# A change to a kernel

A Trainium2 kernel in raw Bass. Each change is traced through the code before it is run; then its result is given, and at the end why.

## The inputs

From the reference program:

~~~python
D_MODEL = 1024
BATCH = 1
SEQ = 1024
DEPTH = 1
DEC_BATCH = 1
DEC_SEQ = 32
PAST_LEN = 256
CHUNK = 64
GLA_HEADS = 4
GLA_DK = 128
GLA_DV = 128
GLA_RANK = 16
GLA_TAU = 16.0
SWA_HEADS = 8
SWA_KV_HEADS = 2
SWA_GROUP = SWA_HEADS // SWA_KV_HEADS
SWA_HD = 64
WINDOW = 128
SWA_BAND = WINDOW // CHUNK
ROPE_DIM = SWA_HD // 4
ROPE_THETA = 500000.0
MEM_TOKENS = 256
MEM_HEADS = 4
MEM_HD = 128
D_FF = 2816
CONV_W = 3
N_BRANCH = 3
ALPHA = (2 * DEPTH) ** 0.25
BETA = (8 * DEPTH) ** -0.25
LN_EPS = 1e-5
IN_SIZES = (GLA_HEADS * GLA_DK, GLA_HEADS * GLA_DK, GLA_HEADS * GLA_DV, GLA_HEADS * GLA_DV, GLA_RANK,
            SWA_HEADS * SWA_HD, SWA_KV_HEADS * SWA_HD, SWA_KV_HEADS * SWA_HD,
            MEM_HEADS * MEM_HD, N_BRANCH * D_MODEL)
IN_COLS = sum(IN_SIZES)
SPLIT_AT = tuple(int(c) for c in np.cumsum(IN_SIZES)[:-1])
kernel_name = "hybrid_gla_swa_mem_convffn_step"
_drawn_inputs = setup_inputs
def setup_inputs(seed: int = 0) -> dict:
    key = jax.random.key(seed)
    ks = iter(jax.random.split(key, 32))
    def nrm(shape, scale):
        return jax.random.normal(next(ks), shape, jnp.float32) * scale
    L, D, F = DEPTH, D_MODEL, D_FF
    return {
        "x_prompt": nrm((BATCH, SEQ, D), 1.0),
        "x_sample": nrm((DEC_BATCH, DEC_SEQ, D), 1.0),
        "cache_swa_k": nrm((L, DEC_BATCH, WINDOW, SWA_KV_HEADS, SWA_HD), 1.0),
        "cache_swa_v": nrm((L, DEC_BATCH, WINDOW, SWA_KV_HEADS, SWA_HD), 1.0),
        "state_gla": nrm((L, DEC_BATCH, GLA_HEADS, GLA_DK, GLA_DV), 1.0),
        "cache_mem_k": nrm((L, DEC_BATCH, MEM_TOKENS, MEM_HEADS, MEM_HD), 1.0),
        "cache_mem_v": nrm((L, DEC_BATCH, MEM_TOKENS, MEM_HEADS, MEM_HD), 1.0),
        "cache_ffn_conv": nrm((L, DEC_BATCH, CONV_W - 1, 2 * F), 1.0),
        "mem_prompt": nrm((BATCH, MEM_TOKENS, D), 1.0),
        "ln1_g": 1.0 + nrm((L, D), 0.02),
        "ln1_b": nrm((L, D), 0.02),
        "ln2_g": 1.0 + nrm((L, D), 0.02),
        "ln2_b": nrm((L, D), 0.02),
        "w_in": nrm((L, D, IN_COLS), D ** -0.5),
        "b_gate": nrm((L, N_BRANCH * D), 0.02),
        "w_gla_a2": nrm((L, GLA_RANK, GLA_HEADS * GLA_DK), GLA_RANK ** -0.5),
        "b_gla_a": nrm((L, GLA_HEADS * GLA_DK), 0.1),
        "gla_norm_g": 1.0 + nrm((L, GLA_DV), 0.02),
        "swa_sinks": nrm((L, SWA_HEADS), 0.5),
        "w_mem_kv": nrm((L, D, 2 * MEM_HEADS * MEM_HD), D ** -0.5),
        "w_br_gla": nrm((L, GLA_HEADS * GLA_DV, D), (GLA_HEADS * GLA_DV) ** -0.5),
        "w_br_swa": nrm((L, SWA_HEADS * SWA_HD, D), (SWA_HEADS * SWA_HD) ** -0.5),
        "w_br_mem": nrm((L, MEM_HEADS * MEM_HD, D), (MEM_HEADS * MEM_HD) ** -0.5),
        "w_o": nrm((L, D, D), D ** -0.5 * BETA),
        "w_up": nrm((L, D, 2 * F), D ** -0.5),
        "conv_w": nrm((L, CONV_W, 2 * F), CONV_W ** -0.5),
        "conv_b": nrm((L, 2 * F), 0.02),
        "w_down": nrm((L, F, D), F ** -0.5 * BETA),
    }
def setup_inputs(seed=0):
    import zlib
    import numpy as np
    out = dict(_drawn_inputs(seed))
    spreads = {}
    factors = {'ln1_g': 2.713,
     'ln1_b': 2.78,
     'ln2_g': 22.515,
     'ln2_b': 23.098,
     'b_gate': 8.0,
     'gla_norm_g': 24.195,
     'swa_sinks': 200.0,
     'conv_b': 6.538,
     'cache_mem_k': 3.519,
     'w_br_swa': 8.0}
    for name, (base, spread) in spreads.items():
        noise = np.random.default_rng([zlib.crc32(name.encode()), seed]).standard_normal(out[name].shape)
        drawn = base * np.exp(spread * noise) if base else spread * noise
        out[name] = __import__('jax').numpy.asarray(drawn.astype(out[name].dtype))
    for name, factor in factors.items():
        out[name] = (out[name] * factor).astype(out[name].dtype)
    return out
~~~

## The kernel

This version passes the check below. Parts that the changes do not touch are left out, as marked.

~~~python
from contextlib import ExitStack
import numpy as np
import concourse.bass as bass
from concourse import mybir
F32 = mybir.dt.float32
F32R = mybir.dt.float32r
I32 = mybir.dt.int32
ALU = mybir.AluOpType
ACT = mybir.ActivationFunctionType
AX_X = mybir.AxisListType.X
P = 128
D = 1024
# ... lines 13 to 93 left out
class Semaphores:
    def __init__(self, sem):
# ... lines 96 to 100 left out
        self.rows_turned, self.x_hi_done, self.x_lo_done = map(sem, ("rows_turned", "x_hi_done", "x_lo_done"))
# ... lines 102 to 135 left out
        self.x_summed, self.a_summed, self.kept = map(sem, ("x_summed", "a_summed", "kept"))
# ... lines 137 to 147 left out
def program(nc, I, O, ctx):
# ... lines 149 to 281 left out
    ln_b = n.take("ln_b", [P, D], F32)
    x_free = at("x_free", [P, 2 * KD, TT], F32, offset=X_AT)
    x_free_r = at("x_free_r", [P, 2 * KD, TT], F32R, offset=X_AT)
    def block_of(t, row, col):
        return t[:, 4 * row:4 * row + 4, 256 * col:256 * col + 256]
    PLACE_HI = ((0, 0), (1, 0), (2, 0), (0, 2), (2, 2), (0, 3), (3, 0))
    PLACE_LO = ((0, 1), (1, 1), (2, 1), (1, 2), (3, 2), (1, 3), (3, 1))
    f = Arena(nc, Z_AT, Z_BYTES)
    xs_hi, xs_lo, xs_sum = ([[block_of(t, *place) for place in places]] for t, places in
                            ((x_free_r, PLACE_HI), (x_free_r, PLACE_LO), (x_free, PLACE_LO)))
    second = {}
    for j in (3, 1, 2, 4, 5, 6, 0):
        if j == 6:
            snap = f.take("snap", [P, 2, 2 * 265], F32)
        second[j] = (f.take(f"xs_hi{j}", [P, 4, HALF[1]], F32R), f.at, f.take(f"xs_lo{j}", [P, 4, HALF[1]], F32R))
    xs_hi.append([second[j][0][:, :, :] for j in range(NA)])
    xs_lo.append([second[j][2][:, :, :] for j in range(NA)])
    xs_sum.append([at(f"xs_sum{j}", [P, 4, HALF[1]], F32, offset=second[j][1])[:, :, :] for j in range(NA)])
    A_AT = [R_AT + 8192 + 4096 * j if j < 4 else ROWS_AT + 4096 * (1, 2, 0)[j - 4] for j in range(NA)]
    a_hi = [at(f"a_hi{j}", [P, 4, P], F32R, offset=A_AT[j]) for j in range(NA)]
    a_lo = [at(f"a_lo{j}", [P, 4, P], F32R, offset=A_AT[j] + 2048) for j in range(NA)]
    snap_u = at("snap_u", [P, 2 * 265], F32, offset=LNB_AT)
    a_sum = [f.take("a_sum0", [P, 4, P], F32)[:, :, :], at("a_sum1", [P, 4, P], F32, offset=align(LNB_AT + 2 * 265 * 4))[:, :, :]]
    assert align(LNB_AT + 2 * 265 * 4) + 2048 <= B_AT + B_BYTES
    a_sum_first = [a_sum[0], block_of(x_free, 2, 3)[:, :, 0:P]]
    snap_u_first = block_of(x_free, 3, 3)[:, 0, :]
    def raw4(par, half, i):
        if par:
            return block_of(x_free, 2 + half, 3)[:, :, i * P:(i + 1) * P]
        return w_raw[half][:, 4 * i:4 * i + 4, :]
    f1 = Arena(nc, B_AT, KD * TF * 4)
    u = [[f1.take(f"u{i}{j}", [P, GAP + TF], F32) for j in range(2)] for i in range(2)]
    conv = [f1.take(f"conv{j}", [P, TF], F32) for j in range(2)]
    tails = f1.take("tails", [P, 4, NF * 2], F32)
    tails_T = [f1.take(f"tails_T{i}", [88, P], F32) for i in range(2)]
    h_raw = [f1.take(f"h_raw{i}", [P, 2, DW], F32) for i in range(2)]
    h_hi = [at(f"h_hi{i}", [P, NF, DW], F32R, offset=(Z_AT, X_AT + KD * TT * 4)[i]) for i in range(2)]
    h_lo = [at(f"h_lo{i}", [P, NF, DW], F32R, offset=(X_AT, Z_AT + NF * DW * 4)[i]) for i in range(2)]
    fm = [at(f"fm{i}", [P, KD, DW], F32, offset=B_AT + KD * DW * 4 * i) for i in range(2)]
    y_late = [at(f"y_late{i}", [P, D], F32, offset=X_AT + KD * TT * 4 + 4096 * i) for i in range(6)]
    y_rows = [rows[0], rows[1], rows[0]] + y_late
    psum = ctx.enter_context(nc.psum_tensor("banks", [P, 8, 512], F32))
    bank = lambda b: psum[:, b, :]
    bank4 = lambda b: psum[:, b, :].rearrange("p (h c) -> p h c", h=4)
    pair8 = lambda b: psum[:, b:b + 2, :].rearrange("p b (h c) -> p (b h) c", c=P)
    gates = nc.dram_tensor("gates_scratch", (3 * KD, P, TT), F32, kind="Internal").ap()
    x1_keep = nc.dram_tensor("x1_keep", (P, KD, TF), F32, kind="Internal").ap()
    h_keep = nc.dram_tensor("h_keep", (P, NF, TF), F32, kind="Internal").ap()
    w_in = I["w_in"].rearrange("l (k p) c -> p (l k) c", p=P)
    w_kv = I["w_mem_kv"].rearrange("l (k p) c -> p (l k) c", p=P)
    w_up = I["w_up"].rearrange("l (k p) c -> p (l k) c", p=P)
    w_o = I["w_o"].rearrange("l (k p) c -> p (l k) c", p=P)
    w_down = I["w_down"].rearrange("l (f p) c -> p (l f) c", p=P)
    w_br_mem = I["w_br_mem"].rearrange("l (k p) c -> p (l k) c", p=P)
    w_br_gla = I["w_br_gla"].rearrange("l (k p) c -> p (l k) c", p=P)
    w_br_swa = I["w_br_swa"].rearrange("l (g k p) c -> g p (l k) c", g=2, p=64)
    ATT_CHUNKS = (0, 1, 8, 9, 2, 3, 4, 5, 6, 7)
    ROPE_CHUNKS = (0, 1, 8, 2, 3)
    BRANCHES = (2, 0, 1)
    PS_GA, PS_GATE_A, PS_ATT, PS_MEM, PS_GATE_B, PS_END = 48, 51, 99, 129, 133, 157
    q = Semaphores(sem)
    w_landed = [sem(f"w_landed{i}") for i in range(2)]
    x_landed = [sem(f"x_landed{i}") for i in range(6)]
    gate_stored = [sem(f"gate_stored{i}") for i in range(3)]
    gate_landed = [sem(f"gate_landed{i}") for i in range(2)]
    y_stored, y_first = sem("y_stored"), sem("y_first")
    raw_b_landed, x1_back = sem("raw_b_landed"), sem("x1_back")
    h_landed = [sem(f"h_landed{i}") for i in range(2)]
    X_GROUP = (0, 1, 2, 3, 3, 4, 4, 5, 5)
    def tile_of(turn, slot):
        return turn * 2 + slot
    def tok(t):
        return (SAMPLE, DEC) if isinstance(t, int) and t == NT else (t * P, P)
    def rope_ready(c):
        return PS_ATT + 3 * ATT_CHUNKS.index(c) + 3
    def keep_cols(t):
        return (SAMPLE, TF - SAMPLE) if t == NT else (t * P, P + GAP if t == NT - 1 else P)
    block = ctx.enter_context(nc.Block())
    LN2_POOL = (0, 1, 2, 3, 4, 6, 7)
    LN2_BANKS = (4, 6, 4, 4, 6, 4, 0, 2, 4)
# ... lines 362 to 367 stand in the diff
    KEPT = 16 * 9
    def wo_at(t):
        return TT - P if t == NT else t * P
    def mix_bank(p):
        return 4 - 2 * (p % 2)
    def x1_block(s, kh, ch):
        w = HALF[s]
        return x1f[s][:, 4 * kh:4 * kh + 4, ch * w:ch * w + w]
    def x1_cols(c, w):
        return x1f[0][:, :, c:c + w] if c < 512 else x1f[1][:, :, c - 512:c - 512 + w]
    def a_count(c, j):
        return FIRST_ORDER.index(j) + 1 if isinstance(c, int) and c == 0 else c * NA + (ORDER.index(j) + 1)
    def raw_count(c, par):
        if par:
            return 64 if isinstance(c, int) and c < 2 else c * 32 + 32
        return 32 * (W0 + 1) if isinstance(c, int) and c < 2 else c * 16 + 32 * (W0 + 1)
    def wait_raw(engine, c, par):
        if par:
            engine.wait_ge(raw_b_landed, raw_count(c, par))
        else:
            for half in range(2):
                engine.wait_ge(w_landed[half], raw_count(c, par))
    def bank_a(par, s):
        return (0, 3)[par] + 4 * s
    def bank_b(s):
        return 1 + 4 * s
    def bank_c(s):
        return 2 + 4 * s
    def passes(q_):
        g, rest = divmod(q_, 22)
        mh, k2 = divmod(rest, 11)
        return g, mh, k2
    def h_of(q_):
        if q_ < 22:
            return (q_,) + (q_ // 11, q_ % 11)
        if 33 <= q_ < 44:
            return (q_ - 11, 2, q_ - 33)
        return None
    @block.sync
    def _(sp):
        def load(turn, slot, halves):
            if not (isinstance(turn, int) and turn == 0):
                sp.wait_ge(q.w_split_lo, tile_of(turn, slot) - 1)
            for dst, src in halves:
                sp.dma_start(dst, src).then_inc(w_landed[slot], 16)
        def cols(turn, slot, w, c):
            load(turn, slot, [(w_raw[slot][:, 4 * i:4 * i + 4, :], w[:, 4 * i:4 * i + 4, bass.ds(c, P)]) for i in range(2)])
        def swa_q(turn, slot, k):
            load(turn, slot, [(w_raw[slot][:, :, 64 * i:64 * i + 64],
                               w_in[:, :, bass.ds(C_SQ + 256 * i + k * 64, 64)]) for i in range(2)])
        def flat(slot, i, n):
            return w_raw[slot][:, 4 * i:4 * i + 4, :].rearrange("p k c -> p (k c)")
        sp.dma_start(ident[:, :], I["c_ident"]).then_inc(q.consts, 16)
        for t in range(9):
            if t < NT:
                sp.dma_start(x_rows[:, t, :], I["x_prompt"][0, t * P:(t + 1) * P, :]).then_inc(x_landed[X_GROUP[t]], 16)
            else:
                sp.dma_start(x_rows[0:DEC, t, :], I["x_sample"][0]).then_inc(x_landed[X_GROUP[t]], 16)
            if t == 1:
                cols(0, 0, w_in, C_GQ)
            if t == 4:
                conv_rows = I["conv_w"].rearrange("l w (j p) -> (l w j) p", p=P)
                sp.dma_start(prow[0][0:88, :], conv_rows[0:88]).then_inc(q.params, 16)
                sp.dma_start(prow[0][88:112, :], I["b_gate"].rearrange("l (j p) -> (l j) p", p=P)).then_inc(q.params, 16)
                sp.dma_start(prow[1][0:44, :], conv_rows[88:132]).then_inc(q.params, 16)
                sp.dma_start(prow[1][44:88, :], I["conv_b"].rearrange("l (j p) -> (l j) p", p=P)).then_inc(q.params, 16)
                sp.dma_start(prow[1][88:89, :], I["gla_norm_g"]).then_inc(q.params, 16)
                sp.dma_start(prow[2][0:88, :], I["cache_ffn_conv"].rearrange("l b w (j p) -> (l b w j) p", p=P)).then_inc(q.params, 16)
                sp.dma_start(sink[:, :], I["swa_sinks"].to_broadcast([P, 8])).then_inc(q.params, 16)
            if t == 5:
                cols(0, 1, w_in, C_GQ + P)
        sp.dma_start(cumsum[:, :], I["c_cumsum"]).then_inc(q.gla_consts, 16)
        sp.dma_start(causal[:, :], I["c_causal"]).then_inc(q.gla_consts, 16)
        sp.dma_start(wga[:, :, :], w_in[:, :, C_GA:C_GA + RANK]).then_inc(q.gla_consts, 16)
        for half in range(2):
            sp.dma_start(wa2[RANK * half:RANK * (half + 1), :], I["w_gla_a2"][0]).then_inc(q.gla_consts, 16)
        sp.dma_start(wa2[32:33, :], I["b_gla_a"]).then_inc(q.gla_consts, 16)
        with sp.Fori(1, 8) as i:
            for j in range(2):
                cols(i, j, w_in, i * 256 + C_GQ + j * P)
# ... lines 448 to 632 left out
        for t in range(6, 9):
            if t in LN2_POOL:
                sp.wait_ge(q.y_shifted, LN2_POOL.index(t) + 1)
# ... lines 636 to 777 left out
    def _(pe):
# ... lines 779 to 1121 left out
        def block_product(c, par, s, j, first=False):
            w = HALF[s]
            if first:
                pe.wait_ge(q.x_lo_done, X0 + X_ORDER.index((s, j)) + 1)
# ... lines 1126 to 1228 left out
    def _(act):
# ... lines 1230 to 1412 left out
            values_out(k, r, SAMPLE, DEC)
            if r == 0:
                exp_unit(k + 2, None, 2, k % 2, DEC, 2 * P)
            if r < 2:
                branch_hi(r)
        split_hi(T_MERGE // 2, 1)
        def merge_tile(i, k):
            for j in range(2):
                act.wait_ge(gate_landed[j], i * 96 + 16 * (k + 1))
                col = PBG + k % 3 * KD + i * 4 + 2 * (k // 3) + j
                act.activation(gate_in[j][:, :], gate_in[j][:, :], ACT.Sigmoid, bias=prm[:, col:col + 1]).then_inc(q.gate_sig, 1)
                if k % 3 == 0 and (i, k) != (0, 0):
                    mix_out(i * 4 + (2 * (k // 3) - 2 + j))
        def wo_split(k):
            act.wait_ge(*wo_landed(k))
            act.activation(wo_hi[:, WO_PLACE[k], :], wo_raw(k), ACT.Copy).then_inc(q.w_split_hi, 1)
        def mix_out(mm):
            act.wait_ge(q.acc_ready, mm + 1)
            if isinstance(mm, int) and mm == KD - 1:
                act.wait_ge(q.stored, 16 * 6)
            act.activation(act_hi[:, bass.ds(mm, 1), :], mix_acc[:, bass.ds(mm, 1), :], ACT.Copy).then_inc(q.mix_hi_done, 1)
        merge_tile(0, 0)
        act.wait_ge(q.o_evac, 3 * NT + 3)
        act.wait_ge(q.st_memv, 16)
        act.wait_ge(q.v_out_ready, 1)
        for gi in range(3):
            act.wait_ge(gate_stored[gi], 16 * 24)
        act.wait_ge(q.k_turned, 1)
        for place in range(3, 6):
            branch_hi(place)
        act.activation(k_out[:, :], bank(4)[:, 0:P], ACT.Copy)
        act.activation(k_out_s[:, :], bank(4)[0:DEC, P:2 * P], ACT.Copy).then_inc(q.k_out_ready, 1)
        for place in range(6, 9):
            branch_hi(place)
        for k in range(6):
            if k:
                merge_tile(0, k)
            split_hi((T_MERGE + k + 2) // 2, k % 2, used=(q.y_mm, 6 * (k + 1)))
        for k in range(6):
            merge_tile(1, k)
            if k < 4:
                split_hi((T_MERGE + k + 8) // 2, k % 2, used=(q.y_mm, 36 + 6 * (k + 1)))
        for k in range(4):
            wo_split(k)
        act.wait_ge(q.part_done, 72)
        act.wait_ge(q.acc_ready, KD)
        wo_split(4)
        mix_out(6)
        wo_split(5)
        mix_out(7)
        wo_split(6)
        wo_split(7)
        def ln_sd_step(b, w, lt):
            act.wait_ge(q.aggr_done, lt + 1)
            act.activation(ln_sd[b][0:w, :], ln_mv[b][0:w, 1:2], ACT.Sqrt, bias=eps[0:w, 0:1]).then_inc(q.sd_done, 1)
        def x1_out(p):
            c, w = tok(TILES[p])
            act.wait_ge(q.x1_turned, p + 1)
            act.activation(x1_cols(c, w), pair8(6)[:, :, P - w:P], ACT.Copy).then_inc(q.x1_acc_done, 1)
        def a_split(c, par, j, sums=a_sum):
            first = isinstance(c, int) and c == 0
            if j in (0, 3, 6):
                wait_raw(act, c, par)
                src = raw4(par, j // 6, int(j > 0))
            else:
                place = {1: 0, 2: 1, 4: 2, 5: 3}[j]
                act.wait_ge(q.a_summed, c * 4 + place + 1)
                src = sums[place % 2]
            if isinstance(c, int) and c == 1:
                act.wait_ge(q.prod_mm[1], SECOND_SLICE.index(j) + 1)
            elif not first:
                act.wait_ge(q.prod_mm[1], c * NA - NA + j + 1)
            elif j == 4:
                act.wait_ge(q.x1_turned, 8)
            elif j == 5:
                act.wait_ge(q.scaled, 9)
            elif j == 6:
                act.wait_ge(q.x1_turned, 9)
            act.activation(a_hi[j][:, :, :], src, ACT.Copy).then_inc(q.a_hi_done, 1)
        def x_split(s, j):
# ... lines 1493 to 1499 stand in the diff
            else:
                act.wait_ge(q.out_mm, 9)
            act.activation(xs_hi[s][j], src, ACT.Copy).then_inc(q.x_hi_done, 1)
        def x_split_early(place, j):
            act.wait_ge(q.x1_acc_done, 7)
            act.wait_ge(q.half_turned, place + 1)
            act.activation(xs_hi[1][j], x1_block(1, int(j > 0), 0), ACT.Copy).then_inc(q.x_hi_done, 1)
        ln_sd_step(0, P, 0)
        for p in range(1, 8):
            x1_out(p - 1)
            ln_sd_step(p % 2, P, p)
            if p == 4:
                act.wait_ge(q.x1_acc_done, 4)
                x_split(0, 0)
                a_split(0, 0, 0)
                a_split(0, 0, 1, a_sum_first)
            if p == 5:
                x_split(0, 1)
                x_split(0, 2)
                a_split(0, 0, 3)
            if p == 6:
                x_split(0, 6)
                x_split(0, 3)
            if p == 7:
                x_split(0, 4)
        def snap_out(c, s, n_, dst, src, w):
            if isinstance(c, int) and c == 0 and s == 1:
                act.wait_ge(q.prod_mm[s], (1, 3, 4, 7)[n_])
            else:
                act.wait_ge(q.prod_mm[s], c * NA + (1, 2, 3, 7)[n_])
            if n_ == 0 and not (isinstance(c, int) and c == 0):
                act.wait_ge(q.combined[s], c * 3)
            act.activation(dst, bank(src)[:, 0:w], ACT.Copy).then_inc(q.snapped[s], 1)
        def p1_out(c, par, s):
            snap_out(c, s, 0, snap[:, 0, 256 * s:256 * s + HALF[s]], bank_a(par, s), HALF[s])
        def p5_out(c, par, s):
            snap_out(c, s, 1, snap[:, 1, 256 * s:256 * s + HALF[s]], bank_b(s), HALF[s])
        def u2_out(c, par, s):
            snap_out(c, s, 2, snap_u[:, 256 * s:256 * s + HALF[s]], bank_a(par, s), HALF[s])
        def c21_out(c, par, s):
            snap_out(c, s, 3, u[par][1][:, GAP + BASE[s]:GAP + BASE[s] + HALF[s]], bank_a(par, s), HALF[s])
        def tap(c, par, half):
            j = c + half * NF
            if half == 0:
                for s in range(2):
                    act.wait_ge(q.combined[s], c * 3 + 3)
                if not (isinstance(c, int) and c == 0):
                    act.wait_ge(q.hmul_done, c)
            else:
                for s in range(2):
                    act.wait_ge(q.snapped[s], c * 4 + 4)
                if not (isinstance(c, int) and c == 0):
                    act.wait_ge(q.kept, c * 16 + KEPT)
            act.wait_ge(q.u_edged, c * 6 + 3 * half + 3)
            act.activation(conv[half][:, :], u[par][half][:, GAP:GAP + TF], ACT.Identity, scale=prm[:, bass.ds(j + PW2, 1)],
                           bias=prm[:, bass.ds(j + PCB, 1)]).then_inc(q.tap_done, 1)
        def gelu(c):
            act.wait_ge(q.conv_done, c * 4 + 2)
            act.activation(conv[0][:, :], conv[0][:, :], ACT.Gelu_apprx_tanh).then_inc(q.gelu_done, 1)
        x_split_early(0, 0)
        x_split_early(1, 3)
# ... lines 1561 to 1588 stand in the diff
        act.wait_ge(q.kept, KEPT)
        tap(0, 0, 0)
        def window(c, par, last=False):
            nxt = 1 - par
            tap(c - 1, nxt, 1)
            p1_out(c, par, 0)
            p1_out(c, par, 1)
            if not last:
                a_split(c + 1, nxt, 0)
            p5_out(c, par, 0)
            gelu(c - 1)
            p5_out(c, par, 1)
            if not last:
                a_split(c + 1, nxt, 1)
            u2_out(c, par, 0)
            u2_out(c, par, 1)
            if not last:
                a_split(c + 1, nxt, 2)
                a_split(c + 1, nxt, 3)
                a_split(c + 1, nxt, 4)
                a_split(c + 1, nxt, 5)
            if last:
                return
            c21_out(c, par, 0)
            tap(c, par, 0)
            c21_out(c, par, 1)
            a_split(c + 1, nxt, 6)
        def d_split(q_):
            act.wait_ge(w_landed[q_ % 2], 32 * (W0 + NF // 2 + q_ // 2 + 1))
            if q_ >= 2:
                act.wait_ge(q.d_mm, q_ - 1)
            else:
                act.wait_ge(q.prod_mm[1], LAST * NA + 1 + q_)
            act.activation(w_hi[q_ % 2][:, :, :], w_raw[q_ % 2][:, :, :], ACT.Copy).then_inc(q.w_split_hi, 1)
        def h_split(n_, g, k2):
            w = DG[g][1]
            act.wait_ge(h_landed[n_ % 2], 16 * (n_ // 2 + 1))
            if g == 0:
                act.wait_ge(q.prod_mm[1], LAST * NA + 4)
            elif g == 1:
                act.wait_ge(q.prod_mm[1], NF * NA)
                act.wait_ge(q.combined[1], 3 * NF)
            else:
                act.wait_ge(q.d_mm, 22)
            act.activation(h_hi[g % 2][:, 2 * k2:2 * k2 + 2, 0:w], h_raw[n_ % 2][:, :, 0:w], ACT.Copy).then_inc(q.x_hi_done, 1)
        window(1, 1)
        with act.Fori(1, NF // 2 - 1) as i:
            window(i * 2, 0)
            window(i * 2 + 1, 1)
        window(LAST - 1, 0)
        window(LAST, 1, True)
        d_split(0)
        h_split(*h_of(0))
        d_split(1)
        h_split(*h_of(1))
        c21_out(LAST, 1, 0)
        tap(LAST, 1, 0)
        c21_out(LAST, 1, 1)
        tap(LAST, 1, 1)
        h_split(*h_of(2))
        d_split(2)
        gelu(LAST)
        def ln2_out(t):
            act.wait_ge(q.scaled, 9 + t + 1)
            act.wait_ge(q.rs_done, 9 + t + 1)
            act.activation(y_rows[t][:, :], y_rows[t][:, :], ACT.Identity, scale=ln_rs[t % 2][:, 0:1]).then_inc(q.y_scaled, 1)
        for q_ in range(2, ND):
            if q_ > 2:
                d_split(q_)
                if h_of(q_):
                    h_split(*h_of(q_))
            g, mh, k2 = passes(q_)
            if q_ == 18:
                act.wait_ge(q.tails_turned, 1)
                for s in range(2):
                    act.activation(tails_T[s][:, :], bank(0)[0:88, s * P:(s + 1) * P], ACT.Copy).then_inc(q.tails_ready, 1)
            if g and mh == 0:
                if k2 in (4, 6, 8):
                    t = 3 * (g - 1) + (k2 - 4) // 2
                    ln_sd_step(t % 2, tok(t)[1], 9 + t)
# ... lines 1669 to 1677 left out
    def _(dve):
# ... lines 1679 to 1931 left out
        def inverse_sd(lt, b, w):
            dve.wait_ge(q.sd_done, lt + 1)
            if lt - 11 in LN2_POOL:
                dve.wait_ge(q.y_scaled, LN2_POOL.index(lt - 11) + 1)
# ... lines 1936 to 1957 left out
        def a_low(c, par, j, sums=a_sum):
            dve.wait_ge(q.a_hi_done, a_count(c, j))
            src = raw4(par, j // 6, int(j > 0)) if j in (0, 3, 6) else sums[{1: 0, 2: 1, 4: 0, 5: 1}[j]]
            dve.tensor_tensor(a_lo[j][:, :, :], src, a_hi[j][:, :, :].bitcast(F32), ALU.subtract).then_inc(q.a_lo_done, 1)
        def x_sum(s, j):
            b11, b12, b21, b22 = (x1_block(s, kh, ch) for kh in range(2) for ch in range(2))
            d = xs_sum[s]
            if j == 1:
                dve.wait_ge(q.x1_acc_done, (4, 9)[s])
                dve.tensor_tensor(d[1], b12, b11, ALU.subtract).then_inc(q.x_summed, 1)
            if j == 2:
                dve.wait_ge(q.x_summed, 4 * s + 1)
                dve.tensor_tensor(d[2], b22, d[1], ALU.subtract).then_inc(q.x_summed, 1)
            if j == 6:
                dve.wait_ge(q.x_summed, 4 * s + 2)
                dve.tensor_tensor(d[6], b21, d[2], ALU.subtract).then_inc(q.x_summed, 1)
            if j == 4:
                dve.wait_ge(q.out_mm, 6)
                dve.tensor_tensor(d[4], b22, b12, ALU.subtract).then_inc(q.x_summed, 1)
        def x_low(s, j):
            dve.wait_ge(q.x_hi_done, X0 + X_ORDER.index((s, j)) + 1)
            if j in (0, 3, 5):
                src = x1_block(s, int(j > 0), int(j == 5))
            else:
                if j in (1, 2):
                    dve.wait_ge(q.x_summed, 4 * s + j + 1)
                src = xs_sum[s][j]
            dve.tensor_tensor(xs_lo[s][j], src, xs_hi[s][j].bitcast(F32), ALU.subtract).then_inc(q.x_lo_done, 1)
        def combine(c, par, s, n_):
            w, base = HALF[s], BASE[s]
            dve.wait_ge(q.prod_mm[s], c * NA + (4, 5, 6)[n_])
            dve.wait_ge(q.snapped[s], c * 4 + n_ + 1)
            if n_ == 0 and s == 0 and not (isinstance(c, int) and c < 2):
                dve.wait_ge(q.u_edged, c * 6 - 6)
                dve.wait_ge(q.tap_done, c * 2 - 2)
            kept_u = snap_u_first if isinstance(c, int) and c == 0 and s == 0 else snap_u[:, :]
            other = (snap[:, 0], snap[:, 1], kept_u)[n_][:, 256 * s:256 * s + w]
            src = bank((bank_c(s), bank_a(par, s), bank_b(s))[n_])[:, 0:w]
            at_ = base + (0, w, w)[n_]
            dve.tensor_tensor(u[par][n_ % 2][:, GAP + at_:GAP + at_ + w], src, other, ALU.add).then_inc(q.combined[s], 1)
        def taps(c, par, half):
            j = c + half * NF
            buf, dst = u[par][half], conv[half]
            dve.wait_ge(q.tap_done, c * 2 + half + 1)
            dve.scalar_tensor_tensor(dst[:, :], buf[:, 0:TF], prm[:, bass.ds(j + PW0, 1)], dst[:, :], ALU.mult, ALU.add)\
                .then_inc(q.conv_done, 1)
            dve.wait_ge(q.conv_done, c * 4 + 2 * half + 1)
            dve.scalar_tensor_tensor(dst[:, :], buf[:, 1:TF + 1], prm[:, bass.ds(j + PW1, 1)], dst[:, :], ALU.mult, ALU.add)\
                .then_inc(q.conv_done, 1)
        def h_mul(c):
            dve.wait_ge(q.gelu_done, c + 1)
            dve.wait_ge(q.conv_done, c * 4 + 4)
            dve.tensor_tensor(conv[1][:, :], conv[0][:, :], conv[1][:, :], ALU.mult).then_inc(q.hmul_done, 1)
        dve.memset(x1f[1][:, :, SEQ - 512:SAMPLE - 512], 0.0)
        dve.memset(x1f[1][:, :, TT - 512:TF - 512], 0.0).then_inc(q.cleared, 1)
        for p in range(8):
            ln1(p)
            if p == 4:
                x_sum(0, 1)
                x_low(0, 0)
                a_low(0, 0, 0)
                a_low(0, 0, 1, a_sum_first)
            if p == 5:
                x_sum(0, 2)
                x_low(0, 1)
                x_sum(0, 6)
                x_low(0, 2)
                a_low(0, 0, 3)
            if p == 6:
                x_low(0, 6)
                x_sum(0, 4)
                x_low(0, 3)
            if p == 7:
                x_low(0, 4)
                x_low(1, 0)
                x_low(1, 3)
        ln1_stats(8)
        a_low(0, 0, 2, a_sum_first)
        ln1_gain(8)
        ln1_shift(8)
        a_low(0, 0, 4, a_sum_first)
        x_low(0, 5)
        a_low(0, 0, 5, a_sum_first)
        dve.wait_ge(q.kept, 16 * 8)
        combine(0, 0, 0, 0)
        combine(0, 0, 0, 1)
        a_low(0, 0, 6)
        x_sum(1, 1)
# ... lines 2046 to 2065 stand in the diff
            a_low(1, 1, j)
        dve.wait_ge(q.cleared, 4)
        def window(c, par, last=False):
            nxt = 1 - par
            taps(c - 1, nxt, 0)
            if not last:
                a_low(c + 1, nxt, 0)
            taps(c - 1, nxt, 1)
            if not last:
                a_low(c + 1, nxt, 1)
            h_mul(c - 1)
            if not last:
                a_low(c + 1, nxt, 2)
            combine(c, par, 0, 0)
            combine(c, par, 1, 0)
            if not last:
                a_low(c + 1, nxt, 3)
            combine(c, par, 0, 1)
            combine(c, par, 1, 1)
            if not last:
                a_low(c + 1, nxt, 4)
                a_low(c + 1, nxt, 5)
            combine(c, par, 0, 2)
            combine(c, par, 1, 2)
            if not last:
                a_low(c + 1, nxt, 6)
        def d_low(q_):
            dve.wait_ge(q.w_split_hi, D0 + q_ + 1)
            if q_ < 2:
                dve.wait_ge(q.prod_mm[1], LAST * NA + 3 + q_)
            dve.tensor_tensor(w_lo[q_ % 2][:, :, :], w_raw[q_ % 2][:, :, :], w_hi[q_ % 2][:, :, :].bitcast(F32), ALU.subtract)\
                .then_inc(q.w_split_lo, 1)
        def h_low(n_, g, k2):
            w = DG[g][1]
            dve.wait_ge(q.x_hi_done, H0 + n_ + 1)
            if g == 0:
                dve.wait_ge(q.prod_mm[0], LAST * NA + 6)
            dve.tensor_tensor(h_lo[g % 2][:, 2 * k2:2 * k2 + 2, 0:w], h_raw[n_ % 2][:, :, 0:w],
                              h_hi[g % 2][:, 2 * k2:2 * k2 + 2, 0:w].bitcast(F32), ALU.subtract).then_inc(q.x_lo_done, 1)
        def fm_add(n_, mm):
            g, mh = divmod(n_, 2)
            w = DG[g][1]
            if mm < 3:
                dve.wait_ge(q.out_mm, 9 + 3 * n_ + mm + 1)
            else:
                dve.wait_ge(q.d_mm, 11 * (n_ + 1))
            dve.wait_ge(x1_back, 16 * KD * (g + 1))
            dst = fm[g % 2][:, 4 * mh + mm, 0:w]
            dve.scalar_tensor_tensor(dst, dst, ALPHA, bank(4 * mh + mm)[:, 0:w], ALU.mult, ALU.add).then_inc(q.out_free, 1)
        def ln2_stats(t):
            b, w = t % 2, tok(t)[1]
            dve.wait_ge(q.rows_turned, 9 + t + 1)
            stats(9 + t, b, w, [bank(LN2_BANKS[t] + s)[0:w, :] for s in range(2)])
        def ln2_gain(t):
            b, w = t % 2, tok(t)[1]
            if t == 2:
                dve.wait_ge(y_first, 16)
            if t == 3:
                dve.wait_ge(q.d_mm, 44)
            src = psum[0:w, LN2_BANKS[t]:LN2_BANKS[t] + 2, :].rearrange("p b c -> p (b c)")
            gain(9 + t, b, w, y_rows[t][0:w, :], src, 64)
        def ln2_scale(t):
            inverse_sd(9 + t, t % 2, tok(t)[1])
            if t not in LN2_POOL:
                shift(9 + t, t % 2, tok(t)[1], y_rows[t][0:tok(t)[1], :])
        window(1, 1)
        with dve.Fori(1, NF // 2 - 1) as i:
            window(i * 2, 0)
            window(i * 2 + 1, 1)
        window(LAST - 1, 0)
        window(LAST, 1, True)
        d_low(0)
        h_low(*h_of(0))
        d_low(1)
        h_low(*h_of(1))
        taps(LAST, 1, 0)
        h_low(*h_of(2))
        d_low(2)
        taps(LAST, 1, 1)
        for q_ in range(3, ND):
# ... lines 2146 to 2197 left out
~~~

## The check

Each version is built for the chip and then run in the instruction-level simulator with its race detector on. The run must end, and the outputs must be finite and agree with the reference within bounds. A version can fail by a data race, a semaphore race, a deadlock, NaN or inf, wrong values, a read of memory that it has not written, or a refusal by the build. The simulator fills memory that was never written with NaN and refuses most reads of bytes that still belong to an earlier tile.

## Change 1, to the kernel above

~~~diff
--- before.py
+++ after.py
@@ -362,6 +362,7 @@
     LAST = NF - 1
     ND = 6 * 11
     X_ORDER = ((0, 0), (0, 1), (0, 2), (0, 6), (0, 3), (0, 4), (1, 0), (1, 3), (0, 5), (1, 1), (1, 2), (1, 4), (1, 5), (1, 6))
+    X_SUMS = ((1, 2, 6, 4), (1, 2, 4, 6))
     X0, H0 = 9, 9 + len(X_ORDER)
     D0 = T_FFN
     W0 = T_WO // 2 + 1
@@ -1493,7 +1494,7 @@
             if j in (0, 3, 5):
                 src = x1_block(s, int(j > 0), int(j == 5))
             else:
-                act.wait_ge(q.x_summed, 4 * s + {1: 1, 2: 2, 6: 3, 4: 4}[j])
+                act.wait_ge(q.x_summed, 4 * s + X_SUMS[s].index(j) + 1)
                 src = xs_sum[s][j]
             if s == 0:
                 act.wait_ge(q.out_mm, {3: 6, 4: 6, 5: 9}.get(j, 4))
@@ -1561,28 +1562,27 @@
         x1_out(7)
         a_split(0, 0, 2, a_sum_first)
         ln_sd_step(0, P, 8)
+        p1_out(0, 0, 0)
         x_split(0, 5)
-        p1_out(0, 0, 0)
         p5_out(0, 0, 0)
         a_split(0, 0, 4, a_sum_first)
         snap_out(0, 0, 2, snap_u_first, bank_a(0, 0), HALF[0])
         a_split(0, 0, 5, a_sum_first)
+        a_split(0, 0, 6)
         x1_out(8)
-        a_split(0, 0, 6)
         act.wait_ge(q.x1_acc_done, 9)
         act.wait_ge(q.cleared, 3)
         x_split(1, 1)
         x_split(1, 2)
         act.wait_ge(q.kept, 16 * 8)
         c21_out(0, 0, 0)
+        p1_out(0, 0, 1)
         x_split(1, 4)
-        p1_out(0, 0, 1)
         x_split(1, 5)
         p5_out(0, 0, 1)
+        u2_out(0, 0, 1)
         x_split(1, 6)
-        a_split(1, 1, 0)
-        u2_out(0, 0, 1)
-        for j in range(1, 6):
+        for j in range(6):
             a_split(1, 1, j)
         c21_out(0, 0, 1)
         a_split(1, 1, 6)
@@ -2046,20 +2046,19 @@
         combine(0, 0, 0, 2)
         x_sum(1, 2)
         x_low(1, 1)
+        x_sum(1, 4)
+        x_low(1, 2)
         x_sum(1, 6)
-        x_low(1, 2)
-        x_sum(1, 4)
         x_low(1, 4)
         x_low(1, 5)
+        combine(0, 0, 1, 0)
+        x_low(1, 6)
+        combine(0, 0, 1, 1)
         for par in range(2):
             for half in range(2):
                 last = dve.memset(u[par][half][:, 0:GAP], 0.0)
         last.then_inc(q.cleared, 1)
-        combine(0, 0, 1, 0)
-        a_low(1, 1, 0)
-        x_low(1, 6)
-        combine(0, 0, 1, 1)
-        for j in range(1, 4):
+        for j in range(4):
             a_low(1, 1, j)
         combine(0, 0, 1, 2)
         for j in range(4, NA):
~~~

### Trace

1. The hunks in order.
 - `X_SUMS` is a new Python tuple.
 - `x_split` takes its `x_summed` count from it.
 - ACT, slice 0: `p1_out(0,0,0)` moves above `x_split(0,5)`, and `a_split(0,0,6)` above `x1_out(8)`.
 - ACT, slice 1: `p1_out(0,0,1)` moves above `x_split(1,4)`, and `u2_out(0,0,1)` above `x_split(1,6)`. `a_split(1,1,0)` joins the loop.
 - DVE: `x_sum(1,4)` goes before `x_low(1,2)`, and `x_sum(1,6)` after it. The combines of slice 1 and `x_low(1,6)` move before the `u` memsets. `a_low(1,1,0)` joins its loop.

2. ACT sum counts. For s=0, `X_SUMS[0]` = (1,2,6,4) gives 1,2,3,4 for j=1,2,6,4, as the old dict did. For s=1 it gives j=1: 5, j=2: 6, j=4: 7, j=6: 8. DVE now issues the sums 1,2,4,6, incrementing `x_summed` to 5,6,7,8. ACT's waits name the right producers.

3. Does early `p1_out(0,0,0)` overwrite live bytes of `snap`, in the Z arena? It used to follow `out_mm` 9 in `x_split(0,5)`. Now `ln_sd_step(0, P, 8)` precedes it with `aggr_done` 9, the statistics of the ninth output tile. The body of `stats` and its `out_mm` wait are left out, so the printed lines show no conflict. It waits for `prod_mm[0]` 1, whose operands j=0 were prepared at p==4, so it does not need `x_split(0,5)`.

4. `a_split(0,0,6)` waits for `x1_turned` 9, and `x1_out(8)` waits for the same 9. The swap adds no circular dependency among the printed waits. The a order stays 4,5,6, so `a_count` holds.

5. Can ACT in slice 1 block? `p1_out(0,0,1)` needs `prod_mm[1]` 1. `u2_out` needs 4, and it now precedes `x_split(1,6)`. X_ORDER puts (1,6) last, after (1,0),(1,3),(1,1),(1,2), which fits four products without j=6. The PE order itself is left out. The x_hi order 1,2,4,5,6 is unchanged, so the indices of `x_low` still match.

6. DVE sums in slice 1. Where do they live? `second[j]` stores `(hi tile, f.at, lo tile)`: `f.at` is evaluated after the hi take and before the lo take. `xs_sum{j}` is placed at `offset=second[j][1]`, which is where `xs_lo{j}` starts. So `xs_sum[1][2]` and `xs_lo[1][2]` are the same bytes, and `x_low` subtracts in place, destroying the sum.

7. Who still needs `d[2]` then? `x_sum(s,6)` computes `d[6] = b21 - d[2]`. The guard in `x_low` is `if j in (1, 2): dve.wait_ge(q.x_summed, 4 * s + j + 1)`. For s=1, j=2 that is 7. Before the change the seventh increment was `x_sum(1,6)`, so `x_low(1,2)` came after the reader. Now the seventh is `x_sum(1,4)`: the guard is met, but it no longer protects `d[2]`.

8. The new DVE sequence by hand: `x_sum(1,2)` (6), `x_low(1,1)` waits 6, `x_sum(1,4)` (7), `x_low(1,2)` waits 7 and writes the low part over `d[2]`, incrementing `x_lo_done`. Next `x_sum(1,6)` waits only `4*1+2` = 6, already met, and reads those bytes. Nothing waits on `x_lo_done` between the two.

9. Is this adjacent write and read on one engine ordered? VectorE starts ops in queue order, but the Trainium skill's VectorE page says the DRAIN does not make a same-engine read-after-write safe, and that a semaphore or an intervening op removes the stale read. None stands here. The kernel waits for its own DVE increments elsewhere, in `taps` on `conv_done` and in `x_sum` on `x_summed`. The read of `d[2]` is therefore unordered against `x_low(1,2)`'s write.

10. What are the values, supposing program order? `d[2]` holds the residue of b22-d[1], close to zero, so `d[6]` becomes about b21 instead of b21-d[2]. ACT splits it at `x_summed` 8 and product 6 of slice 1 is wrong, feeding `u` for columns of the second half.

11. Remaining places. `x_sum(1,4)` writes `xs_sum[1][4]`, a separate block, after `x_sum(1,1)` waited for `x1_acc_done` 9. The memsets write `u[..][:, 0:GAP]`, while combine writes from `GAP+base`, so they are disjoint. Combines n=0 and 1 need `snapped[1]` 1 and 2, given before `x_split(1,6)`. `a_low(1,1,0..3)` keeps its order.

12. Weighing: the in-place write of `x_low(1,2)` before `x_sum(1,6)` is certain in program order. It would give wrong values, but the pair has no semaphore between write and read, so the race detector should meet it first, ahead of any output comparison. Forecast: a data race on `xs_lo2`/`xs_sum2`, with wrong values as the second possibility.

Verdict before the run: it fails with a data race (chance of passing: 3 in 100).

### Result

The version failed with a data race.

~~~text
RaceCondition: Single-core race (core 0)
READ(xs_sum2_195) without proper synchronization with prior op WRITE(xs_lo2_183) which is DVE instruction #798, but this READ is only synchronized with DVE instructions through #797.
Prior Instruction I-12011 : DVE TensorTensor wait:S[x_summed]>=7 out=[dt.float32r@xs_lo2_183_set:[[1096, 128], [1, 1096]]] in=[dt.float32@xs_sum2_195_set:[[1096, 128], [1, 1096]], dt.float32@xs_hi2_182_set:[[1096, 128], [1, 1096]]] op=AluOpType.subtract  update:S[x_lo_done]++1
Current Instruction I-12013 : DVE TensorTensor wait:S[x_summed]>=6 out=[dt.float32@xs_sum6_199_set:[[1096, 128], [1, 1096]]] in=[dt.float32@x1f1_56_set+2192:[[4384, 128], [548, 4], [1, 274]], dt.float32@xs_sum2_195_set:[[1096, 128], [1, 1096]]] op=AluOpType.subtract  update:S[x_summed]++1
~~~

## Trying a fix

Steps 7 to 9 found this: prior I-12011 is `x_low(1, 2)`, waiting `x_summed` 7 and writing `xs_lo2`; current I-12013 is `x_sum(1, 6)`, waiting 6 and reading `xs_sum2`. The repair must issue `x_sum(1, 6)` first and make `x_low(1, 2)` wait for its increment, 8.

~~~diff
--- before.py
+++ after.py
@@ -1981,5 +1981,5 @@
             else:
                 if j in (1, 2):
-                    dve.wait_ge(q.x_summed, 4 * s + j + 1)
+                    dve.wait_ge(q.x_summed, 4 * s + X_SUMS[s].index({1: 2, 2: 6}[j]) + 1)
                 src = xs_sum[s][j]
             dve.tensor_tensor(xs_lo[s][j], src, xs_hi[s][j].bitcast(F32), ALU.subtract).then_inc(q.x_lo_done, 1)
@@ -2048,6 +2048,6 @@
         x_low(1, 1)
         x_sum(1, 4)
+        x_sum(1, 6)
         x_low(1, 2)
-        x_sum(1, 6)
         x_low(1, 4)
         x_low(1, 5)
~~~

`x_low(1, 2)` now follows `x_sum(1, 6)` and waits for 8, so its in-place write comes after the read. The other guards stay 2, 3 and 6, and the sum order still matches `X_SUMS`. No wait refers to a later operation of its own queue. The remaining risk is a second fault among the moved combines and snapshots, whose PE order is left out; their counts look consistent, so passing is likely. Chance of passing: 87 in 100.

The patched version passed the check.

The run confirms that the new order and wait close the race without exposing another fault; the patched version was not run on a chip. The patch cures the fault. It gives up one reordering of the change, `x_low(1, 2)` ahead of `x_sum(1, 6)`, and keeps the sum order 1, 2, 4, 6 with `X_SUMS`. Restoring the old order of sums 4 and 6, in `X_SUMS` too, would be another place to mend. The reader's increment would then be 7, so the count of 8, which the try says the repair must use, belongs only to the order 1, 2, 4, 6. The two hunks were not tested apart.

## Why change 1 failed

The deciding rule comes from the code: an in-place `x_low` may run only once the last reader of that sum has finished. Before the change, the count in the guard of `x_low` for j=2 was supplied by that reader, so one wait covered both the sum's producer and its reader.

A chip would be harmed: in program order `d[6]` becomes `b21` minus a low-part residue instead of `b21 - d[2]`, and the DRAIN named in step 9 gives no safety.

The trace in hindsight. The forecast was right. Steps 6 to 8 decided it, and the message bears out the missing order that step 9 claimed.

One step is loose: step 1 says that the combines of slice 1 move before the `u` memsets, but only n=0 and n=1 do, and `combine(0, 0, 1, 2)` stays after them. The verdict does not depend on it.

Steps 3 and 5 rested on left-out lines (`stats`, the PE order), and step 5's fit with "four products without j=6" was a guess. The patched version keeps those ACT moves and passes, which settles both doubts for the simulator. The wrong values of step 10 were not shown by a run, since the race was reported first.

To carry over. When steps that increment a shared counter are reordered, recompute for every wait on it which step now supplies that count, including guards that protect a reader from an in-place overwrite of aliased bytes. Renumbering one consumer, as `X_SUMS` did for ACT, does not cover the others.
